# A change to a kernel

A Trainium2 kernel in raw Bass. Each change is traced through the code before it is run; then its result is given, and at the end why.

## The inputs

From the reference program:

~~~python
D_MODEL = 1024
BATCH = 1
SEQ = 2048
DEPTH = 1
DEC_BATCH = 8
DEC_SEQ = 1
PAST_LEN = 4096
PAGE_SIZE = 128
HEAD_DIM = 64
CONV_WIDTH = D_MODEL // 4
CONV_K = 3
FOX_WIDTH = D_MODEL // 2
FOX_HEADS = FOX_WIDTH // HEAD_DIM
MEM_WIDTH = D_MODEL // 4
MEM_HEADS = MEM_WIDTH // HEAD_DIM
MEM_LEN = 256
MIX_WIDTH = CONV_WIDTH + FOX_WIDTH + MEM_WIDTH
D_FF = -(-8 * D_MODEL // (3 * 256)) * 256
Q_BLOCK = 128
EPS = 1e-6
IN_SIZES = (CONV_WIDTH, CONV_WIDTH, CONV_WIDTH, FOX_WIDTH, FOX_WIDTH, FOX_WIDTH, FOX_HEADS, MEM_WIDTH)
IN_WIDTH = sum(IN_SIZES)
kernel_name = "hymba_conv_fox_memory_decode_step"
_drawn_inputs = setup_inputs
def setup_inputs(seed: int = 0) -> dict:
    key = jax.random.key(seed)
    ks = jax.random.split(key, 24)
    n_pages = PAST_LEN // PAGE_SIZE
    n_pool = (DEC_BATCH * n_pages * 5) // 4
    f32 = jnp.float32
    nrm = lambda k, shape, s=1.0: jax.random.normal(k, shape, f32) * s
    page_table = jax.random.permutation(ks[0], n_pool)[:DEC_BATCH * n_pages].reshape(DEC_BATCH, n_pages).astype(jnp.int32)
    return {
        "x_prompt": nrm(ks[1], (BATCH, SEQ, D_MODEL)),
        "x_sample": nrm(ks[2], (DEC_BATCH, DEC_SEQ, D_MODEL)),
        "mem_prompt": nrm(ks[3], (BATCH, MEM_LEN, D_MODEL)),
        "cache_k": nrm(ks[4], (DEPTH, n_pool, PAGE_SIZE, FOX_HEADS, HEAD_DIM)),
        "cache_v": nrm(ks[5], (DEPTH, n_pool, PAGE_SIZE, FOX_HEADS, HEAD_DIM)),
        "cache_logf": jax.nn.log_sigmoid(2.0 + nrm(ks[6], (DEPTH, n_pool, PAGE_SIZE, FOX_HEADS), 1.0)),
        "state_conv": nrm(ks[7], (DEPTH, DEC_BATCH, CONV_K - 1, CONV_WIDTH)),
        "cache_mem_k": nrm(ks[8], (DEPTH, DEC_BATCH, MEM_LEN, MEM_HEADS, HEAD_DIM)),
        "cache_mem_v": nrm(ks[9], (DEPTH, DEC_BATCH, MEM_LEN, MEM_HEADS, HEAD_DIM)),
        "page_table": page_table,
        "norm1_g": 1.0 + nrm(ks[10], (DEPTH, D_MODEL), 0.1),
        "w_in": nrm(ks[11], (DEPTH, D_MODEL, IN_WIDTH), D_MODEL ** -0.5),
        "b_f": 2.0 + nrm(ks[12], (DEPTH, FOX_HEADS), 0.5),
        "conv_w": nrm(ks[13], (DEPTH, CONV_K, CONV_WIDTH), CONV_K ** -0.5),
        "mem_norm_g": 1.0 + nrm(ks[14], (DEPTH, D_MODEL), 0.1),
        "w_mem_kv": nrm(ks[15], (DEPTH, D_MODEL, 2 * MEM_WIDTH), D_MODEL ** -0.5),
        "out_norm_g": 1.0 + nrm(ks[16], (DEPTH, MIX_WIDTH), 0.1),
        "w_out": nrm(ks[17], (DEPTH, MIX_WIDTH, D_MODEL), MIX_WIDTH ** -0.5),
        "norm2_g": 1.0 + nrm(ks[18], (DEPTH, D_MODEL), 0.1),
        "w_gate": nrm(ks[19], (DEPTH, D_MODEL, D_FF), D_MODEL ** -0.5),
        "w_up": nrm(ks[20], (DEPTH, D_MODEL, D_FF), D_MODEL ** -0.5),
        "w_down": nrm(ks[21], (DEPTH, D_FF, D_MODEL), D_FF ** -0.5),
        "final_norm_g": 1.0 + nrm(ks[22], (D_MODEL,), 0.1),
    }
def setup_inputs(seed=0):
    import zlib
    import numpy as np
    out = dict(_drawn_inputs(seed))
    spreads = {}
    factors = {}
    for name, (base, spread) in spreads.items():
        noise = np.random.default_rng([zlib.crc32(name.encode()), seed]).standard_normal(out[name].shape)
        drawn = base * np.exp(spread * noise) if base else spread * noise
        out[name] = __import__('jax').numpy.asarray(drawn.astype(out[name].dtype))
    for name, factor in factors.items():
        out[name] = (out[name] * factor).astype(out[name].dtype)
    return out
~~~

## The kernel

This version passes the check below. Parts that the changes do not touch are left out, as marked.

~~~python
import itertools
from collections import namedtuple
from contextlib import ExitStack, contextmanager
import concourse.bass as bass
from concourse import mybir
F32 = mybir.dt.float32
F32R = mybir.dt.float32r
I32 = mybir.dt.int32
U32 = mybir.dt.uint32
ALU = mybir.AluOpType
ACT = mybir.ActivationFunctionType
AX = mybir.AxisListType
# ... lines 13 to 15 left out
P = 128
D = 1024
SEQ = 2048
HD = 64
CW = 256
FW = 512
MW = 256
FH = FW // HD
MH = MW // HD
MEM = 256
DB = 8
PAGES = 32
D_FF = 2816
DT = D // P
# ... lines 30 to 32 left out
PAIRS = FT // 2
# ... lines 34 to 115 left out
def project_all(nc, c, io, scratch, dec, shared, common, key_pages, last_page, first_head, y_first):
    W = 428
    NB = 6
    RAWS, SPLIT, XS, OUTS, KEYS = 3, 5, 5, 4, 4
    SPLIT_BEFORE, LOAD_BEFORE = 4, 6
    GATE0 = FCOL - (NB - 1) * W
    FIRST, SECOND = (1, 2, 3, 4, 0, 5), (5, 1, 2, 3, 4, 0)
    LOADED = FIRST + SECOND[1:]
# ... lines 124 to 143 left out
        cols = w_cols(item)
# ... lines 145 to 148 left out
        half, k, grp, j = n // 48, n // 8 % NB, n // 4 % 2, n % 4
# ... lines 150 to 156 left out
        half, _, grp, _, _ = step_of(n)
        return [0, 1] if half == 2 else [8 * half + 4 * grp + k for k in range(4)]
    def banks_at(n):
        half, cb, _, _, _ = step_of(n)
# ... lines 161 to 210 left out
    with ExitStack() as ctx:
        sb, psum = alloc(ctx, nc)
        h_hi = (c.halves[:].rearrange("p (d t) -> p d t", d=DT // 2), sb("h_hi", [P, DT // 2, 8 * P], F32R))
        h_lo = sb("h_lo", [P, DT, 8 * P], F32R)
        at = RAWS * 2 * W
        raw = common[:, 0:at].rearrange("p (r n) -> p r n", r=RAWS)
        hi, lo = sb("w_hi", [P, SPLIT, 2 * W], F32R), sb("w_lo", [P, SPLIT, 2 * W], F32R)
# ... lines 218 to 229 left out
        head_of, before = sb("head_of", [P, FH]), sb("tile_before", [P, NT, FH])
        g_tok = sb("gate_logits", [P, NT, FH])
        low, soft = sb("gate_low", [P, P]), sb("gate_soft", [P, P])
# ... lines 233 to 263 left out
        with stage(nc, names) as (block, s):
# ... lines 265 to 284 left out
            def sample_block(n):
                if 0 <= n < 48:
                    half, b, grp, j, _ = step_of(n)
# ... lines 288 to 291 left out
            def _(sp):
                def load_unit(u):
                    src = io.x_sample if u == SAMPLE else io.x_prompt[(u - TILE0) * P:(u - TILE0 + 1) * P, :] if u < MEM0 else io.mem_prompt[(u - MEM0) * P:(u - MEM0 + 1) * P, :]
# ... lines 295 to 297 left out
                def load_item(item):
# ... lines 299 to 301 left out
                    src = (w_in if item < 4 * len(LOADED) else w_mem)[:, d0:d0 + 2, w_cols(item)]
# ... lines 303 to 341 left out
                for g in range(2):
                    half = io.page_table[4 * g:4 * g + 4, :].rearrange("b n -> (b n)").unsqueeze(1)
                    sp.dma_start(c.page_index[:, g:g + 1], half.bitcast(U32)).then_inc(s.tables, 16)
                done = 0
# ... lines 346 to 401 left out
            def _(pool):
# ... lines 403 to 431 left out
                done = 0
# ... lines 433 to 453 left out
            def _(act):
# ... lines 455 to 468 left out
                def turned_hi(u, half):
                    k = job_index[u, half]
                    src = ps_t[:, k % 2, :]
# ... lines 472 to 478 left out
                def evacuate(n):
                    half, b, _, _, _ = step_of(n)
                    for k, t in enumerate(tiles_at(n)):
                        e = evacuated_by[n, k]
                        src = ps[:, banks_at(n)[k], :]
# ... lines 484 to 493 left out
                def store_group(n):
                    _, b, _, _, _ = step_of(n)
                    for k, t in enumerate(tiles_at(n)):
                        e = evacuated_by[n, k]
                        act.wait_ge(s.evac, e)
                        src, sem = out[:, (e - 1) % OUTS, :], stored[(e - 1) % OUTS]
# ... lines 500 to 570 left out
            def _(dve):
# ... lines 572 to 584 left out
                def turned_lo(u, half):
                    k = job_index[u, half]
                    src = ps_t[:, k % 2, :]
# ... lines 588 to 622 left out
                def link(ins):
# ... lines 624 to 626 left out
                own = c.ident[0:DB, 0:DB].unsqueeze(2).to_broadcast([DB, DB, FH])
                finish_constants(dve, c, soft, s)
                done = 0
                for n in steps():
# ... lines 631 to 646 left out
                    if n == CUM_AT + 2:
# ... lines 648 to 650 left out
                        for g in range(2):
                            added = dve.tensor_tensor(page_cum[:, g], page_cum[:, g], ps_t[:, 1, g * FH:(g + 1) * FH].unsqueeze(1).to_broadcast([P, P, FH]),
# ... lines 653 to 703 left out
            def _(pe):
# ... lines 705 to 733 left out
                for n in steps():
# ... lines 735 to 739 left out
                    half, b, grp, j, item = step_of(n)
# ... lines 741 to 852 left out
def attend(nc, c, a, io, scratch, dec, key_of, cache, last_page, y_first, first_root):
    LAG = 3
    BANKS = 3
# ... lines 856 to 859 left out
    for own, work in attention_phases():
# ... lines 861 to 863 left out
        for after, item in work:
# ... lines 865 to 920 left out
        part, at = row_cols(head, i)
# ... lines 922 to 947 left out
    with ExitStack() as ctx:
# ... lines 949 to 955 left out
        with stage(nc, names) as (block, s):
            q_in, k_in, v_in = (s.q0, s.q1), (s.k0, s.k1), (s.v0, s.v1)
            conv_in = (s.conv_in0, s.conv_in1)
            q_copied = (s.q_copied1, s.q_copied2, s.q_copied3)
            page_in, stored, row_stored = (s.page0, s.page1, s.page2), c.chunk_stored, c.row_stored
# ... lines 961 to 991 left out
            def _(sp):
# ... lines 993 to 1036 left out
                done = 0
# ... lines 1038 to 1239 left out
            def _(act):
# ... lines 1241 to 1243 left out
                def exps(piece):
# ... lines 1245 to 1249 left out
                    for r, i in enumerate(piece.rows):
                        out = probs(piece.head, i, 0, (i + 1) * P if fox else MEM)
                        src = out if fox else ps_s[:, piece_index[piece] % 2, r * MEM:(r + 1) * MEM]
# ... lines 1253 to 1255 left out
                for n in range(SLOTS_ALL):
# ... lines 1257 to 1272 left out
                    for item in items_at(n):
                        if isinstance(item, Turn):
                            act.wait_ge(s.in_turned, turn_index[item] + 1)
                            src = ps_t[:, bank_of[item], :]
# ... lines 1277 to 1322 left out
            def _(dve):
                waited = set()
                def lows(piece):
# ... lines 1326 to 1343 left out
                    low = a.low[:, parity, i:i + 1] if piece.last else a.first_low[:, i:i + 1]
# ... lines 1345 to 1347 left out
                for n in range(SLOTS_ALL):
                    for item in items_at(n - 1):
                        if isinstance(item, Turn):
                            src = ps_t[:, bank_of[item], :]
# ... lines 1352 to 1396 left out
def combine(nc, c, io, scratch, dec, first, y_first, first_root, stock, lead):
# ... lines 1398 to 1402 left out
    FIRST = 6
# ... lines 1404 to 1411 left out
    def turned_columns(k):
        if k == SAMP:
            return [(COLUMNS[-1] + half * WIDTHS[-1] + PROMPT[-1], half * SHARE, (half + 1) * SHARE) for half in range(2)]
        split = min(max(STARTS[-1] + PROMPT[-1] - k * P, 0), P)
        return [(k * P + t0 + shift, t0, t1) for shift, t0, t1 in ((0, 0, split), (SHARE, split, P)) if t0 < t1]
    def turned_stores(k):
        return 16 * sum(len(turned_columns(j)) for j in range(k % 2, k + 1, 2))
    with ExitStack() as ctx:
        sb, psum = alloc(ctx, nc)
        xn, gain_t = sb("x_normed", [P, D]), c.gain_t
# ... lines 1422 to 1434 left out
        at = 0
        rows, at = stock[:, at:at + PW], at + PW
        own, at = stock[:, at:at + 4 * MW].rearrange("p (r i n) -> p r i n", r=2, i=2), at + 4 * MW
        state, at = stock[:, at:at + 3 * CW].rearrange("p (k n) -> p k n", k=3), at + 3 * CW
        weighted, at = stock[:, at:at + 3 * CW].rearrange("p (k n) -> p k n", k=3), at + 3 * CW
        own_head, at = stock[:, at:at + MW], at + MW
        pick = stock[:, at:at + DB * DB].rearrange("p (a b) -> p a b", a=DB)
        at = S1 * PART
        fox_rows, at = stock[:, at:at + FW], at + FW
        new_value, at = stock[:, at:at + FW], at + FW
        last, at = stock[:, at:at + 2 * CW], at + 2 * CW
        last_u, at = stock[:, at:at + CW], at + CW
        u = stock[:, at:at + 3 * CW].rearrange("p (k n) -> p k n", k=3)
        at = PARTS_END
# ... lines 1449 to 1454 stand in the diff
        ss, rstd = sb("sum_squares", [P, N, 3]), sb("rstd", [P, N, 3])
        sm, ones_8 = sb("sums", [P, NS + NM]), sb("ones_8", [P, DB])
        small, wide = sb("small", [P, 2, FH]), sb("wide", [P, DB, FH])
        h_out = sb("h_turned", [P, 2, DT, P])
        ps_t, ps_y = psum("ps_turned", [P, 2, BLK]), psum("ps_y", [P, 2, D])
# ... lines 1460 to 1470 stand in the diff
                if d in IN_RESIDUAL:
                    return x[:, d - 3, :]
# ... lines 1473 to 1476 left out
            def _(sp):
# ... lines 1478 to 1500 left out
                def residual_rows(k):
                    if k >= 3:
                        sp.wait_ge(stored[k % 3], 16 * (k // 3))
                        sp.wait_ge(s.x_normed, k - 2)
# ... lines 1505 to 1508 left out
                def store(k):
                    sp.wait_ge(s.res, k + 1)
                    sp.dma_start(scratch.x1[k * P:k * P + rows_of(k), :], x[0:rows_of(k), k % 3, :]).then_inc(c.last_x if k == SAMP else stored[k % 3], 16)
                def store_turned(k):
                    sp.wait_ge(s.h_made, 2 * k + 2)
                    for at, t0, t1 in turned_columns(k):
                        sp.dma_start(scratch.h2t.rearrange("(d p) t -> p d t", p=P)[:, :, at:at + t1 - t0],
# ... lines 1516 to 1521 stand in the diff
                for parity in range(2):
                    sp.wait_ge(c.row_stored[parity], 16 * (DB // 2))
# ... lines 1524 to 1534 left out
                sp.dma_start(gain_t[:], io.norm2_g.rearrange("l (d p) -> p (l d)", p=P), allow_slow_non_contiguous=True).then_inc(s.gain_t_in, 16)
                sp.dma_start(rows[0:DB, :], scratch.samp).then_inc(s.s_in, 16)
                sp.dma_start(fox_rows[0:DB, :], scratch.samp_fox).then_inc(s.s_in, 16)
                sp.dma_start(state[0:DB, 0:2, :], io.state_conv.rearrange("l b k c -> (l b) k c")).then_inc(s.s_in, 16)
                sp.dma_start(last[0:PAD, :], scratch.proj[SEQ:SEQ + PAD, CW:3 * CW]).then_inc(s.s_in, 16)
                for k in range(N):
                    if k + 3 < NT:
                        tile(k + 3)
                    if k >= 1:
# ... lines 1544 to 1549 stand in the diff
                        sp.wait_ge(s.w_lo, DT)
                        sp.dma_start(mem_v, io.cache_mem_v.rearrange("l b (t p) h d -> p (l b) t (h d)", p=P)).then_inc(s.v_in, 16)
                    if k == FIRST + ROUNDS + 1:
                        sp.wait_ge(s.m_made, ROUNDS)
                        for g in range(2):
                            sp.dma_start(first[:, g], gate_up_weights(io, g)).then_inc(s.ahead, 16)
                    if k == SAMP - 3:
                        sp.wait_ge(s.s_row, 1)
                        sp.wait_ge(s.s_stored, 32)
                        for slot in range(2):
                            sp.wait_ge(h_stored[slot], 48)
                        load_tokens(sp, scratch, stock, 0, s.tokens_in, s.tokens_in)
                    if k == FIRST:
                        sp.wait_ge(s.state_done, 1)
                        sp.dma_start(io.new_conv_s.rearrange("b k c -> b k c"), state[0:DB, 1:3, :]).then_inc(s.s_stored, 16)
                        sp.wait_ge(s.last_done, 1)
                        sp.dma_start(io.new_conv, last_u[0:PAD, :]).then_inc(s.s_stored, 16)
# ... lines 1567 to 1572 stand in the diff
                    sp.wait_ge(h_stored[k % 2], turned_stores(k))
                sp.wait_ge(s.s_stored, 32)
                sp.wait_ge(s.ahead, 32)
                sp.wait_ge(s.tokens_in, 64)
            @block.gpsimd
            def _(pool):
                def token_sums(k):
                    if k == N - 2:
                        pool.wait_ge(s.tokens_in, 64)
                        pool.wait_ge(s.s_stored, 32)
                        pool.wait_ge(s.s_row, 1)
                        pool.tensor_tensor(parts[:, S1], parts[:, S3], parts[:, A22], ALU.add).then_inc(s.tok_step, 1)
                    elif k == N - 1:
                        pool.wait_ge(s.tok_step, 1)
                        pool.tensor_tensor(parts[:, S2], parts[:, S1], parts[:, A11], ALU.subtract).then_inc(s.tok_step, 1)
                        pool.tensor_tensor(parts[:, S3], parts[:, A11], parts[:, S3], ALU.subtract)
                def ahead_combos(g, half):
                    b11, b12, b21, b22 = weight_blocks(first[:, g])
                    t = {name: (combos, combos_second)[g][:, SLOT[name]] for name in ("t1", "t2", "t3", "t4")}
# ... lines 1592 to 1598 stand in the diff
                        pool.wait_ge(s.t_step, 2 * g + 1)
                        pool.tensor_tensor(t["t2"], b22, t["t1"], ALU.subtract).then_inc(s.t_step, 1)
                        pool.wait_ge(s.t_step, 2 * g + 2)
                        pool.tensor_tensor(t["t4"], b21, t["t2"], ALU.subtract)
                def conv(k):
# ... lines 1604 to 1607 left out
                    pool.tensor_tensor(u, ch[k % 2][:, :, 0:CW], ch[k % 2][:, :, CW:2 * CW], ALU.mult).then_inc(s.conv_step, 1)
# ... lines 1609 to 1662 left out
            def _(act):
# ... lines 1664 to 1669 left out
                def square(k):
                    if k == SAMP:
                        act.wait_ge(s.s_row, 1)
# ... lines 1673 to 1678 left out
                    for m, (at, width) in enumerate(groups):
                        done = act.activation(junk[:, at:at + width], y[k % 3][:, at:at + width], ACT.Square, accum_out=ss[:, k, m:m + 1])
                    done.then_inc(s.squared, 1)
                def turned_hi(k):
                    for j in range(2):
                        act.wait_ge(s.turned, 2 * k + j + 1)
# ... lines 1685 to 1690 stand in the diff
                    if k >= 1:
                        act.wait_ge(s.h_turned, 2 * k)
                    act.activation(xn[0:n, :], x[0:n, k % 3, :], ACT.Square, accum_out=ss_x[0:n, k:k + 1]).then_inc(s.x_squared, 1)
                    act.wait_ge(s.x_rstd, k + 1)
                    act.activation(xn[0:n, :], x[0:n, k % 3, :], ACT.Copy, scale=rstd_x[0:n, k:k + 1]).then_inc(s.x_normed, 1)
# ... lines 1696 to 1702 left out
                for k in range(1, N):
# ... lines 1704 to 1706 left out
                    else:
                        act.wait_ge(s.tokens_in, 64)
# ... lines 1709 to 1714 stand in the diff
                act.activation(xn[0:DB, :], x[0:DB, SAMP % 3, :], ACT.Square, accum_out=sample_squares[0:DB])
            @block.vector
            def _(dve):
                links = [0]
                def link(ins):
                    links[0] += 1
                    ins.then_inc(s.link, 1)
                    dve.wait_ge(s.link, links[0])
# ... lines 1723 to 1725 left out
                def normalise(k):
# ... lines 1727 to 1732 left out
                    for m, (at, width) in enumerate(groups):
                        done = dve.scalar_tensor_tensor(out=yn[:, at:at + width], in0=y[k % 3][:, at:at + width], scalar=root[:, m:m + 1],
                                                        in1=gain[:, at:at + width], op0=ALU.mult, op1=ALU.mult)
                    done.then_inc(s.normed, 1)
# ... lines 1737 to 1746 left out
                def turned_x(k):
                    n = rows_of(k)
                    if k == 0:
# ... lines 1750 to 1759 stand in the diff
                    return ap.rearrange("p (h d) -> p h d", d=HD)
                def on_own(source, count, out):
                    mask = c.ident[0:DB, 0:DB].unsqueeze(2).to_broadcast([DB, DB, count])
                    link(dve.tensor_tensor(wide[0:DB, :, 0:count], source.rearrange("p (b h) -> p b h", b=DB), mask, ALU.mult))
                    link(dve.tensor_reduce(out, wide[0:DB, :, 0:count].rearrange("p b h -> p h b"), AX.X, ALU.add))
                def sample_sums():
                    dve.tensor_reduce(sm[:, 0:NS], dec.scores.rearrange("p (b n h) -> p b h n", b=DB, n=PAGES), AX.X, ALU.add)
                    dve.tensor_tensor(sm[:, NS:].rearrange("p (b h) -> p b h", b=DB), mem[:, :, 0, :], mem[:, :, 1, :], ALU.add).then_inc(s.summed, 1)
                def sample_conv():
                    dve.wait_ge(s.s_in, 64)
                    dve.wait_ge(s.conv_w_in, 48)
                    dve.tensor_tensor(last_u[0:PAD, :], last[0:PAD, 0:CW], last[0:PAD, CW:], ALU.mult).then_inc(s.last_done, 1)
                    dve.tensor_tensor(state[0:DB, 2, :], rows[0:DB, CW:2 * CW], rows[0:DB, 2 * CW:3 * CW], ALU.mult).then_inc(s.state_done, 1)
                    dve.wait_ge(s.state_done, 1)
                    for back in range(3):
                        done = dve.tensor_tensor(weighted[0:DB, back, :], state[0:DB, 2 - back, :], conv_w[0:DB, back, :], ALU.mult)
# ... lines 1776 to 1797 left out
                def sample_row():
# ... lines 1799 to 1803 left out
                    dve.tensor_tensor(by_head(at[:, CW + FW:D]), by_head(ps_s[0:DB, 0, :]), dec.r_mem[0:DB, :].unsqueeze(2).to_broadcast([DB, MH, HD]),
                                      ALU.mult).then_inc(s.s_row, 1)
# ... lines 1806 to 1812 left out
                for k in range(N):
                    if k >= 1:
                        split(k)
                    if 1 <= k < N - 1:
                        normalise(k + 1)
                    if k >= 1:
# ... lines 1819 to 1824 stand in the diff
                        sample_conv()
                    if k == 4:
                        sample_inverse()
# ... lines 1828 to 1833 left out
                dve.wait_ge(s.lead_hi, 1)
                dve.tensor_tensor(h_first[:, 1], parts[:, A11, :, 0:WIDTHS[0]], h_first[:, 0].bitcast(F32), ALU.subtract).then_inc(s.lead_lo, 1)
                dve.wait_ge(s.lead_hi, 2)
# ... lines 1837 to 1914 left out
WIDTHS = (344, 344, 340)
PROMPT = (344, 344, 336)
BASES = (0, 344, 688)
STARTS = (0, 688, 1376)
COLUMNS = (0, 688, 1376)
# ... lines 1920 to 1922 left out
ORDER = ("b11", "t2", "t3", "t1", "b21", "t4", "b22")
SLOT = {"t2": 0, "t3": 1, "t1": 2, "t4": 3}
BASE = ({"b21": 4, "b22": 5}, {"b11": 4, "b21": 5, "b22": 6})
TOKENS = SEQ + DB
PART = DT // 2 * max(WIDTHS)
PARTS_END = 6 * PART
# ... lines 1929 to 1934 stand in the diff
    return stock[:, 0:PARTS_END].rearrange("p (i d t) -> p i d t", i=6, d=DT // 2)
def first_operands(halves):
    h, n = DT // 2, WIDTHS[0]
# ... lines 1938 to 1941 left out
def sample_halves(halves):
    at = DT // 2 * (WIDTHS[0] + P)
    return halves[:, at:at + 2 * DT * DB].rearrange("p (s d t) -> p s d t", s=2, d=DT)
def sample_tail(stock):
    at = PARTS_END + 2 * DT * P
# ... lines 1947 to 1950 left out
    first, at = 8, 8 + 2 * j * P
# ... lines 1952 to 1954 left out
def load_tokens(sp, scratch, stock, sc, first_in, others_in):
    n, part = WIDTHS[sc], token_parts(stock)
    src = scratch.h2t.rearrange("(d p) t -> p d t", p=P)
    for dst, d, half in ((A11, 0, 0), (S3, 0, 1), (A22, DT // 2, 1), (A12, DT // 2, 0)):
        at = COLUMNS[sc] + half * n
# ... lines 1960 to 1970 left out
def run_pieces(sc):
    lo, hi = BASES[sc], BASES[sc] + PROMPT[sc]
# ... lines 1973 to 1975 left out
    at = PILE * BLK
# ... lines 1977 to 1985 left out
def gate_up(nc, c, io, scratch, raw, stock, lead):
    SC, ITEMS, M = len(WIDTHS), 2 * PAIRS, len(ORDER)
    N = SC * ITEMS
    W = max(WIDTHS)
    H = DT // 2
    with ExitStack() as ctx:
        sb, psum = alloc(ctx, nc)
        h_first, base_first = first_operands(c.halves)
        h_rest = sb("h_hi", [P, M - 1, H, W], F32R), sb("h_lo", [P, M - 1, H, W], F32R)
        tail_x, tail_h, tail_root, tail_squares = sample_tail(stock)
        first = stock[:, 12 * FW + 5 * D - 2 * W:12 * FW + 5 * D].rearrange("p (b t) -> p b t", b=2)
        part, combo = token_parts(stock), weight_combos(stock)
        w0_hi, w0_lo = sb("w0_hi", [P, M - 1, H, P], F32R), sb("w0_lo", [P, M - 1, H, P], F32R)
        w_hi, w_lo = (w0_hi, sb("w1_hi", [P, M, H, P], F32R)), (w0_lo, sb("w1_lo", [P, M, H, P], F32R))
        u2 = sb("u2", [P, 2, W])
        act_out, sil = [lead[:, 4 * k * W:4 * (k + 1) * W].rearrange("p (a t) -> p a t", a=4) for k in range(2)]
        u3 = lead[:, 8 * W:9 * W]
        combos_second = second_combos(lead)
        last_out = last_results(stock)
# ... lines 2005 to 2013 stand in the diff
                return WIDTHS[g // ITEMS]
            def is_up(g):
# ... lines 2016 to 2020 left out
            def stored_before(q):
                return 16 * sum(len(run_pieces(k // PAIRS)) for k in range(q))
            def all_but_sample(g):
                return PROMPT[g // ITEMS]
            def done(g, name):
                return M * g + ORDER.index(name) + 1
# ... lines 2027 to 2032 left out
            def h_part(m, low, n):
                return h_rest[low][:, m - 1, :, 0:n] if m else h_first[:, low, :, 0:n]
# ... lines 2035 to 2039 left out
            def s_combo(eng, sc, name):
                n = WIDTHS[sc]
                x = [part[:, i, :, 0:n] for i in range(6)]
                step = 4 * sc - 4
                if name == "s1":
                    eng.wait_ge(s.h_in, 48 * sc)
                    eng.wait_ge(s.a11_in, 16 * sc)
                    eng.tensor_tensor(x[S1], x[S3], x[A22], ALU.add).then_inc(s.s_step, 1)
                elif name == "s2":
                    eng.wait_ge(s.s_step, step + 1)
                    eng.tensor_tensor(x[S2], x[S1], x[A11], ALU.subtract).then_inc(s.s_step, 1)
                elif name == "s3":
                    eng.wait_ge(s.s_step, step + 2)
# ... lines 2053 to 2059 stand in the diff
                def weights(g):
                    if g >= N:
                        return
                    if g >= 3:
                        sp.wait_ge(s.b_lo, g - 2)
# ... lines 2065 to 2078 stand in the diff
                sp.wait_ge(c.last_x, 16)
                sp.dma_start(tail_x[0:DB * DT, :], scratch.x1[SEQ:TOKENS, :].rearrange("t (d n) -> (t d) n", d=DT)).then_inc(s.tail_in, 16)
                sp.wait_ge(s.tail_rooted, 1)
                sp.dma_start(scratch.root, tail_squares[0:DB]).then_inc(s.root_out, 16)
                for g in range(N):
                    if g == 1:
                        sp.wait_ge(s.root_out, 16)
                        sp.dma_start(tail_root, scratch.root.rearrange("t o -> o t").to_broadcast([P, DB])).then_inc(s.root_in, 16)
                    if g == 3:
                        sp.wait_ge(s.tail_step, 2)
                        h2t = scratch.h2t.rearrange("(d p) t -> p d t", p=P)
                        for half in range(2):
                            at = COLUMNS[-1] + half * WIDTHS[-1] + PROMPT[-1]
                            sp.dma_start(h2t[:, :, at:at + SHARE], tail_h[:, :, half * SHARE:(half + 1) * SHARE]).then_inc(s.tail_out, 16)
# ... lines 2093 to 2096 left out
                    if g % ITEMS == 2 and g // ITEMS + 1 < SC:
                        tokens(g // ITEMS + 1)
                    if g == 2 * ITEMS + 9:
# ... lines 2100 to 2105 stand in the diff
                        for p, at, t, n in run_pieces(g // ITEMS):
                            dst = scratch.act_c[0:3, p, :, j, at:at + n].rearrange("m p t -> p m t")
                            sp.dma_start(dst, sums_of(g)[:, :, t:t + n]).then_inc(s.sum_stored, 16)
                        for p, at, t, n in run_pieces(g // ITEMS):
                            dst = scratch.act_c[3:7, p, :, j, at:at + n].rearrange("m p t -> p m t")
                            sp.dma_start(dst, out_of(g)[:, :, t:t + n]).then_inc(s.stored, 16)
                        if g // ITEMS == SC - 1:
                            sp.dma_start(scratch.act_s[:, j].rearrange("p s (a t) -> p (s a) t", a=2),
                                         act_out[:, :, all_but_sample(g):width(g)]).then_inc(s.s_stored, 16)
                sp.wait_ge(s.stored, stored_before(N // 2 - 1))
                sp.wait_ge(s.sum_stored, stored_before(N // 2 - 1))
                sp.wait_ge(s.s_stored, 16 * (PAIRS - 1))
                sp.wait_ge(s.ahead, 16 * (PILE + 1))
            @block.gpsimd
            def _(pool):
# ... lines 2121 to 2127 left out
                    pool.tensor_tensor(t["t1"], b12, b11, ALU.subtract).then_inc(s.t_step, 1)
# ... lines 2129 to 2133 left out
                def base_lo(g):
# ... lines 2135 to 2139 left out
                    b, hi, lo = raw[:, g % 2], w_hi[g % 2], w_lo[g % 2]
# ... lines 2141 to 2160 left out
            def _(act):
# ... lines 2162 to 2173 left out
                def base_hi(g):
# ... lines 2175 to 2181 left out
                    hi, b, at, last = w_hi[g % 2], raw[:, g % 2], BASE[g % 2]["b21"], BASE[g % 2]["b22"]
# ... lines 2183 to 2232 left out
            def _(dve):
# ... lines 2234 to 2245 left out
                def base_lo(g):
# ... lines 2247 to 2250 left out
                    if g == 0:
                        dve.tensor_tensor(w_lo[0][:, at], raw[:, 0, H:DT, 0:P], w_hi[0][:, at].bitcast(F32), ALU.subtract).then_inc(s.b_first, 1)
# ... lines 2253 to 2261 stand in the diff
                    dve.wait_ge(s.done, done(g, name))
                    dve.tensor_tensor(dst, base, product(g, name), ALU.add).then_inc(read, 1)
                    if is_up(g):
                        dve.wait_ge(read, g + 1)
                        dve.wait_ge(s.silu, 4 * q + {3: 1, 0: 2, 1: 3, 2: 4}[which])
                        dve.tensor_tensor(dst, dst, sil[:, which, 0:n], ALU.mult).then_inc(s.quarter, 1)
                def act_sums(g, which):
# ... lines 2269 to 2271 left out
                    dve.wait_ge(s.quarter, 4 * q + {0: 2, 1: 3, 2: 4}[which])
# ... lines 2273 to 2322 left out
                    dve.tensor_tensor(u2[:, b, 0:n], u2[:, b, 0:n], product(g, "t1"), ALU.add).then_inc(s.u4, 1)
# ... lines 2324 to 2347 left out
            def _(pe):
                for g in range(N):
# ... lines 2350 to 2355 left out
                    for m, name in enumerate(ORDER):
                        if g == 0 and m in (1, 2):
                            pe.wait_ge(s.t2_lo if m == 1 else s.t_lo, 1)
# ... lines 2359 to 2361 left out
                            pe.wait_ge(s.d_lo, 1)
                        if g == 1 and name == "t2":
                            pe.wait_ge(s.t_lo, 2)
# ... lines 2365 to 2371 stand in the diff
                        if m == 0 and g >= 2:
                            pe.wait_ge(s.c12, g - 1)
                        if m >= 1:
# ... lines 2375 to 2377 left out
                        h_hi, h_lo = h_part(m, 0, n), h_part(m, 1, n)
                        for d in range(H):
                            a_hi, a_lo = all_hi[:, d, :], all_lo[:, d, :]
                            pe.matmul(acc, a_hi, h_hi[:, d, :], start=d == 0, stop=False)
                            pe.matmul(acc, a_hi, h_lo[:, d, :], start=False, stop=False)
                            mm = pe.matmul(acc, a_lo, h_hi[:, d, :], start=False, stop=d == H - 1)
                        mm.then_inc(s.done, 1)
def down(nc, c, io, scratch, common, stock):
    MS, TILES, SLOTS_W, STAGES, BANKS = len(PASSES), PAIRED // P, 14, 3, 5
# ... lines 2387 to 2401 left out
    with ExitStack() as ctx:
# ... lines 2403 to 2413 left out
        at = PARTS_END + 7 * max(WIDTHS)
# ... lines 2415 to 2421 left out
        with stage(nc, names) as (block, s):
# ... lines 2423 to 2440 left out
            def segments(a, p):
                found = []
                for r, base in enumerate(BASES):
                    lo, hi = max(p * P, base), min((p + 1) * P, base + PROMPT[r])
# ... lines 2445 to 2575 left out
            def _(act):
# ... lines 2577 to 2607 left out
                for n in range(N):
# ... lines 2609 to 2611 left out
                    if n == 1:
                        act.wait_ge(s.s_sum, 1)
                        act.wait_ge(s.zeroed, 1)
                        for k in range(3):
                            done = act.activation(parts[:, k, :, 0, :], samp_raw[:, :, k], ACT.Copy)
# ... lines 2617 to 2641 left out
            def _(dve):
# ... lines 2643 to 2650 left out
                def accumulate(n):
# ... lines 2652 to 2657 left out
                    for a, e, op in ADDED[PASSES[m]]:
                        to = acc[:, a, p, e * BLK:(e + 1) * BLK]
                        done = dve.tensor_tensor(to, to, ps[:, n % BANKS, :], op)
# ... lines 2661 to 2673 left out
                for n in range(N):
# ... lines 2675 to 2680 left out
                    if n == 1:
                        dve.wait_ge(s.s_hi, 1)
                        for k in range(3):
                            done = dve.tensor_tensor(parts[:, k, :, 1, :], samp_raw[:, :, k], parts[:, k, :, 0, :].bitcast(F32), ALU.subtract)
# ... lines 2685 to 2706 left out
            def _(pe):
# ... lines 2708 to 2719 left out
                for n in range(N):
# ... lines 2721 to 2740 left out
                    for e in sample_units(n - 1):
                        pe.wait_ge(s.folded, 1)
                        pe.wait_ge(s.s_row, e + 1)
                        if e == 1:
                            pe.wait_ge(s.s_res, 1)
                        pe.matmul(ps[0:DB, FOLD, :], fold[0:PAIR, :], rows[0:PAIR, :], start=True, stop=True).then_inc(s.s_fold, 1)
def decoder_step(nc, io):
# ... lines 2748 to 2754 stand in the diff
    value_pages = io.cache_v.rearrange("l n r h d -> (l n) r (h d)")
    with ExitStack() as whole:
        sb, _ = alloc(whole, nc)
        ident, minus_half = sb("ident", [P, P]), sb("minus_half", [P, 1])
        common, stock = sb("common", [P, 4 * D]), sb("stock", [P, 12 * FW + 5 * D])
# ... lines 2760 to 2763 left out
        lead = kept_sb("lead", [P, LEAD])
        early = whole.enter_context(ExitStack())
        early_sb, _ = alloc(early, nc)
        y_first, first_root = lead[:, 0:D], early_sb("first_root", [P, 3])
        c = group(halves=halves, gain_t=gain_t, ident=ident, minus_half=minus_half, ident_r=early_sb("ident_r", [P, P], F32R), causal_r=early_sb("causal_r", [P, P], F32R),
# ... lines 2769 to 2775 left out
                  chunk_stored=tuple(whole.enter_context(nc.semaphore(f"chunk_stored{k}")) for k in range(NT // QCH)),
                  row_stored=tuple(whole.enter_context(nc.semaphore(f"row_stored{k}")) for k in range(2)),
# ... lines 2778 to 2821 left out
def kernel(**inputs):
# ... lines 2823 to 2827 left out
    for name in _INS:
# ... lines 2829 to 2832 left out
        io[name] = nc.dram_tensor(f"in_{name}", a.shape, mybir.dt.from_np(a.dtype), kind="ExternalInput").ap()
    for name, shape in _OUTS.items():
        io[name] = nc.dram_tensor(f"out_{name}", shape, F32, kind="ExternalOutput").ap()
# ... lines 2836 to 2847 left out
~~~

## The check

Each version is built for the chip and then run in the instruction-level simulator with its race detector on. The run must end, and the outputs must be finite and agree with the reference within bounds. A version can fail by a data race, a semaphore race, a deadlock, NaN or inf, wrong values, a read of memory that it has not written, or a refusal by the build. The simulator fills memory that was never written with NaN and refuses most reads of bytes that still belong to an earlier tile. The race detector takes semaphore waits and drains, with what follows from them, as order. Queue order serves between TensorE's matmuls and transposes, except in the row-tile case below; on another engine it does not order a compute instruction's write after an earlier compute instruction's read, whatever the distance. It also counts as data races, when nothing orders them, two engines on one PSUM bank and 32-partition quadrant, reads included; two matmuls from different row tiles of one tiling mode into one bank and quadrant; and two Pool instructions in which different Q7 cores both read or both write the same 16 partitions, the cores being counted from each operand's start partition. A wait on an engine's compute instruction covers its earlier compute instructions. Most reads of SBUF or PSUM bytes last written under another tensor's name are refused, padding included.

## Change 1, to the kernel above

~~~diff
--- before.py
+++ after.py
@@ -1449,6 +1449,8 @@
         gate, at = stock[:, at:at + 2 * CW].rearrange("p (k n) -> p k n", k=2), at + 2 * CW
         ch_second = stock[:, at:at + 6 * CW].rearrange("p (k n) -> p k n", k=3)
         ch = (sb("conv_c_h", [P, 3, 2 * CW])[:], ch_second)
+        lows = [at.bitcast(F32R).rearrange("p (d t) -> p d t", d=DT)
+                for at in (lead[:, D:2 * D], lead[:, 2 * D:3 * D], ch[0].rearrange("p k n -> p (k n)")[:, 0:D])]
         total_u = sb("conv_sum", [P, CW])
         conv_w = stock[:, PARTS_END + 2 * DT * P:PARTS_END + 2 * DT * P + 3 * CW].rearrange("p (k n) -> p k n", k=3)
         parts, combos = token_parts(stock), weight_combos(stock)
@@ -1460,11 +1462,16 @@
         ps_m, ps_s = psum("ps_m", [P, 2, MW]), psum("ps_s", [P, 2, MW])
         names = ("w_in0 w_in1 w_in2 w_in3 w_hi w_lo gains conv_w_in conv_in0 conv_in1 y_in0 y_in1 y_in2 x_in0 x_in1 x_in2 st0 st1 st2 "
                  "conv conv_step squared var rstd normed turned y_hi y_lo made res "
-                 "ahead h_st0 h_st1 gain_t_in x_squared x_var x_rstd x_normed h_turned h_made s_in v_in own_step state_done zeroed picked summed all_sum inverted m_made masked added link s_conv s_row last_done s_stored tokens_in tok_step t_step lead_hi lead_lo")
+                 "ahead h_st0 h_st1 gain_t_in x_squared x_var x_rstd x_normed h_turned h_made s_in v_in own_step state_done zeroed picked summed all_sum inverted m_made masked added link s_conv s_row last_done s_stored low_hi low_made low_st0 low_st1 low_st2 tokens_in tok_step t_step lead_hi lead_lo")
         with stage(nc, names) as (block, s):
             w_in = (s.w_in0, s.w_in1, s.w_in2, s.w_in3)
             conv_in, y_in, x_in = (s.conv_in0, s.conv_in1), (s.y_in0, s.y_in1, s.y_in2), (s.x_in0, s.x_in1, s.x_in2)
+            low_stored = (s.low_st0, s.low_st1, s.low_st2)
             stored, h_stored = (s.st0, s.st1, s.st2), (s.h_st0, s.h_st1)
+            def low_at(k):
+                return 2 if k == LOW_TILES[-1] else k % 2
+            def low_stores(k):
+                return 16 * sum(len(turned_columns(j)) for j in LOW_TILES if j <= k and low_at(j) == low_at(k))
             def y_part(k, low, d0, d1):
                 return sample_y[:, low, d0:d1] if k == SAMP else y_halves[:, k % 2, low, d0:d1]
             def raw_at(d):
@@ -1516,6 +1523,11 @@
                                      h_out[:, k % 2, :, t0:t1]).then_inc(h_stored[k % 2] if k < N - 2 else c.last_h, 16)
                 for d in IN_RESIDUAL:
                     weight(d)
+                def store_low(k):
+                    sp.wait_ge(s.low_made, LOW_TILES.index(k) + 1)
+                    for at, t0, t1 in turned_columns(k):
+                        sp.dma_start(scratch.h2t_low.rearrange("(d p) t -> p d t", p=P)[:, :, at:at + t1 - t0],
+                                     lows[low_at(k)][:, :, t0:t1].bitcast(F32)).then_inc(low_stored[low_at(k)], 16)
                 for chunk in range(NT // QCH):
                     sp.wait_ge(c.chunk_stored[chunk], 16 * (FH + MH))
                 sp.wait_ge(c.conv_stored, 16 * (CONVS - 1))
@@ -1544,6 +1556,8 @@
                         store(k - 1)
                         if k >= 3:
                             store_turned(k - 3)
+                        if k - 3 in LOW_TILES:
+                            store_low(k - 3)
                         if k + 2 < N:
                             residual_rows(k + 2)
                     if k == 3:
@@ -1567,6 +1581,8 @@
                 store_turned(N - 3)
                 store_turned(N - 2)
                 store(SAMP)
+                for k in LOW_TILES[-3:]:
+                    sp.wait_ge(low_stored[low_at(k)], low_stores(k))
                 for slot in range(3):
                     sp.wait_ge(stored[slot], 16 * ((NT - slot + 2) // 3))
                 for k in (N - 4, N - 3):
@@ -1592,7 +1608,8 @@
                     if half == 0:
                         pool.wait_ge(s.ahead, 32)
                         if g:
-                            pool.wait_ge(s.summed, 1)
+                            for k in LOW_TILES[-3:-1]:
+                                pool.wait_ge(low_stored[low_at(k)], low_stores(k))
                         pool.tensor_tensor(t["t1"], b12, b11, ALU.subtract).then_inc(s.t_step, 1)
                         pool.tensor_tensor(t["t3"], b22, b12, ALU.subtract)
                     else:
@@ -1685,6 +1702,11 @@
                         if k >= 2 and j == 0:
                             act.wait_ge(s.made, k - 1)
                         act.activation(y_part(k, 0, 4 * j, 4 * j + 4), turned_rows(k, j), ACT.Copy).then_inc(s.y_hi, 1)
+                def low_hi(k):
+                    act.wait_ge(s.h_made, 2 * k + 2)
+                    if k - 2 in LOW_TILES and low_at(k - 2) == low_at(k):
+                        act.wait_ge(low_stored[low_at(k)], low_stores(k - 2))
+                    act.activation(lows[low_at(k)], h_out[:, k % 2], ACT.Copy).then_inc(s.low_hi, 1)
                 def normalise_x(k):
                     n = rows_of(k)
                     act.wait_ge(s.res, k + 1)
@@ -1709,6 +1731,8 @@
                         act.activation(h_first[:, 0], parts[:, A11, :, 0:WIDTHS[0]], ACT.Copy).then_inc(s.lead_hi, 1)
                         act.wait_ge(s.ahead, 32)
                         act.activation(base_first[:, 0], weight_blocks(first[:, 0])[0], ACT.Copy).then_inc(s.lead_hi, 1)
+                    if k - 3 in LOW_TILES:
+                        low_hi(k - 3)
                     normalise_x(k - 1)
                 act.wait_ge(s.res, N)
                 act.wait_ge(s.h_turned, 2 * (N - 1))
@@ -1750,10 +1774,16 @@
                         dve.wait_ge(s.gain_t_in, 16)
                     if k >= 2:
                         dve.wait_ge(h_stored[k % 2], turned_stores(k - 2))
+                    if k - 2 in LOW_TILES:
+                        dve.wait_ge(s.low_made, LOW_TILES.index(k - 2) + 1)
                     for j in range(2):
                         dve.wait_ge(s.h_turned, 2 * k + j + 1)
                         dve.tensor_tensor(h_out[:, k % 2, 4 * j:4 * j + 4, 0:n], ps_t[:, j, 0:4 * n].rearrange("p (d t) -> p d t", d=4),
                                           gain_t[:, 4 * j:4 * j + 4].unsqueeze(2).to_broadcast([P, 4, n]), ALU.mult).then_inc(s.h_made, 1)
+                def low(k):
+                    dve.wait_ge(s.low_hi, LOW_TILES.index(k) + 1)
+                    at = lows[low_at(k)]
+                    dve.tensor_tensor(at, h_out[:, k % 2], at.bitcast(F32), ALU.subtract).then_inc(s.low_made, 1)
                 mem = dec.mem_scores[:].rearrange("p (b t h) -> p b t h", b=DB, t=2)
                 heads = [DB, FH, HD]
                 def by_head(ap):
@@ -1819,6 +1849,8 @@
                         residual(k - 1)
                     if k >= 2:
                         turned_x(k - 2)
+                    if k - 3 in LOW_TILES:
+                        low(k - 3)
                     if k == 1:
                         sample_sums()
                     if k == 3:
@@ -1929,6 +1961,8 @@
 A11, A12, S3, A22, S1, S2 = range(6)
 LAST_STORES = 16
 LEAD = 9 * max(WIDTHS)
+LOW_TILES = tuple(range(STARTS[1] // P, (STARTS[2] + PROMPT[2] - 1) // P + 1))
+LOADED = ((), (0, 4, 5), (0, 4))
 def second_combos(lead):
     return lead[:, D:D + 2 * DT * P].rearrange("p (c d n) -> p c d n", c=4, d=DT // 2)
 def token_parts(stock):
@@ -2005,9 +2039,13 @@
         ps = psum("ps_gate_up", [P, 8, BLK])
         source_of = (A11, S2, S3, S1, A12, A22, S2)
         names = ("w_in0 w_in1 t_step t_made t_hi t_lo b_hi b_lo d_lo a11_in h_in s_step h_hi h_lo b_first done p1 u2 u3 u4 c22 c11 c21 c12 silu "
-                 "quarter summed act stored sum_stored s_stored ahead t2_hi t2_lo tail_in tail_var tail_rooted root_out root_in tail_turned tail_step tail_out")
+                 "quarter summed act stored sum_stored s_stored ahead t2_hi t2_lo low_in0 low_in4 low_in5 tail_in tail_var tail_rooted root_out root_in tail_turned tail_step tail_out")
         with stage(nc, names) as (block, s):
             w_in = (s.w_in0, s.w_in1)
+            low_in = {0: s.low_in0, 4: s.low_in4, 5: s.low_in5}
+            def low_count(sc, m):
+                own = sum(1 for k in range(m + 1) if sc == SC - 1 or k not in LOADED[sc])
+                return own - 1 if sc == 0 else low_count(sc - 1, M - 1) + own
             def source(sc, m):
                 return part[:, source_of[m] if sc or m < M - 1 else A11, :, 0:WIDTHS[sc]]
             def width(g):
@@ -2053,7 +2091,7 @@
                     eng.tensor_tensor(x[S3], x[A11], x[S3], ALU.subtract).then_inc(s.s_step, 1)
                 else:
                     eng.wait_ge(s.s_step, step + 3)
-                    eng.wait_ge(s.h_lo, M * sc + 1)
+                    eng.wait_ge(s.h_lo, low_count(sc, 1))
                     eng.tensor_tensor(x[S2], x[A12], x[S2], ALU.subtract).then_inc(s.s_step, 1)
             @block.sync
             def _(sp):
@@ -2065,14 +2103,20 @@
                     sp.wait_ge(s.d_lo, g - 1)
                     sp.dma_start(raw[:, g % 2], gate_up_weights(io, g)).then_inc(w_in[g % 2], 16)
                 def tokens(sc):
-                    sp.wait_ge(s.h_lo, M * sc - 1)
+                    sp.wait_ge(s.h_lo, low_count(sc - 1, M - 1))
                     if sc == SC - 1:
                         sp.wait_ge(c.last_h, LAST_STORES)
                         sp.wait_ge(s.tail_out, 32)
                     load_tokens(sp, scratch, stock, sc, s.a11_in, s.h_in)
+                def token_lows(sc, m):
+                    n, half, d = PROMPT[sc], 1 if m == 5 else 0, 0 if m == 0 else H
+                    at = COLUMNS[sc] + half * WIDTHS[sc]
+                    sp.wait_ge(s.done, M * (ITEMS * sc - 1) + m + 1)
+                    src = scratch.h2t_low.rearrange("(d p) t -> p d t", p=P)[:, d:d + H, at:at + n]
+                    sp.dma_start(h_part(m, 1, n).bitcast(F32), src).then_inc(low_in[m], 16)
                 def down_ahead():
                     pile, acts, _ = down_buffers(stock)
-                    sp.wait_ge(s.h_lo, M * SC - 1)
+                    sp.wait_ge(s.h_lo, low_count(SC - 1, M - 1))
                     for j in range(PILE):
                         sp.dma_start(pile[:, j, :], down_rows(io.w_down)[:, 0, j, 0:BLK]).then_inc(s.ahead, 16)
                     sp.dma_start(acts[0], scratch.act_c[KEPT.index(PASSES[0]), 0]).then_inc(s.ahead, 16)
@@ -2100,6 +2144,9 @@
                         sp.wait_ge(s.stored, stored_before(2 * PAIRS))
                         sp.wait_ge(s.sum_stored, stored_before(2 * PAIRS))
                         down_ahead()
+                    if g % ITEMS == ITEMS - 1 and g // ITEMS + 1 < SC:
+                        for m in LOADED[g // ITEMS + 1]:
+                            token_lows(g // ITEMS + 1, m)
                     if is_up(g) and g < N - 1:
                         j = g % ITEMS // 2
                         sp.wait_ge(s.act, g // 2 + 1)
@@ -2253,9 +2300,12 @@
                         dve.wait_ge(c.last_x, 16)
                     dve.tensor_tensor(w_lo[g % 2][:, last], raw[:, g % 2, H:DT, P:2 * P], w_hi[g % 2][:, last].bitcast(F32), ALU.subtract).then_inc(s.d_lo, 1)
                 def tokens_lo(sc, m):
-                    n = WIDTHS[sc]
+                    if m in LOADED[sc] and sc < SC - 1:
+                        return
+                    cols = slice(PROMPT[sc] if m in LOADED[sc] else 0, WIDTHS[sc])
                     dve.wait_ge(s.h_hi, M * sc + m)
-                    dve.tensor_tensor(h_part(m, 1, n), source(sc, m), h_part(m, 0, n).bitcast(F32), ALU.subtract).then_inc(s.h_lo, 1)
+                    hi, lo = [h_part(m, low, WIDTHS[sc])[:, :, cols] for low in range(2)]
+                    dve.tensor_tensor(lo, source(sc, m)[:, :, cols], hi.bitcast(F32), ALU.subtract).then_inc(s.h_lo, 1)
                 def quarter(g, name, base, which, read):
                     n, b, q = width(g), g % 2, g // 2
                     dst = (out_of(g) if is_up(g) else sil)[:, which, 0:n]
@@ -2365,7 +2415,10 @@
                         if g == 1 and name == "b22":
                             pe.wait_ge(s.d_lo, 2)
                         if i == 0 and (sc or m):
-                            pe.wait_ge(s.h_lo, M * sc + m)
+                            pe.wait_ge(s.h_lo, low_count(sc, m))
+                            if m in LOADED[sc]:
+                                pe.wait_ge(s.h_hi, M * sc + m)
+                                pe.wait_ge(low_in[m], 16 * sc if m < 5 else 16)
                         if g == 1 and name == "t3":
                             pe.wait_ge(s.tail_in, 16)
                             pe.transpose(product_bank(g, name)[:, BLK - DB * DT:], tail_x[0:DB * DT, :], c.ident[0:DB * DT, 0:DB * DT]).then_inc(s.tail_turned, 1)
@@ -2748,7 +2801,7 @@
     def dram(name, shape):
         return nc.dram_tensor(name, shape, F32, kind="Internal").ap()
     scratch = group(proj=io.proj, samp=io.samp, neg_cum=dram("neg_cum", (FH, SEQ)), conv=dram("conv", (CONVS * P, CW)), fox=dram("fox", (SEQ, FW)), mem=dram("mem", (SEQ, MW)),
-                    samp_fox=dram("samp_fox", (DB, FW)), x1=dram("x1", (TOKENS, D)), h2t=dram("h2_turned", (D, TOKENS)),
+                    samp_fox=dram("samp_fox", (DB, FW)), x1=dram("x1", (TOKENS, D)), h2t=dram("h2_turned", (D, TOKENS)), h2t_low=dram("h2_turned_low", (D, TOKENS)),
                     act_c=dram("act_combined", (len(PASSES), PAIRED // P, P, PAIRS, P)), act_s=dram("act_sample", (P, PAIRS, 2, DB)), root=dram("sample_root", (DB, 1)))
     last_page = io.cache_k.shape[1] - 1
     key_pages = io.cache_k.rearrange("l n r h d -> (l n) r (h d)")
~~~

### Trace

**Step 1. Hunks in order.**
- combine buffers: `lows`, three F32R views: `lead[:, D:2D]`, `lead[:, 2D:3D]`, the first D words of `ch[0]`.
- combine names: `low_hi low_made low_st0..2`, with helpers `low_at` and `low_stores`.
- sync: `store_low`, called at `k - 3 in LOW_TILES`; three final waits.
- Pool `ahead_combos`: for g=1, `summed` is replaced by two `low_stored` waits.
- ScalarE: `low_hi(k)`, called before `normalise_x(k - 1)`.
- VectorE: an extra `low_made` wait in `turned_x`; `low(k)` after `turned_x(k - 2)`.
- Globals `LOW_TILES` and `LOADED`.
- gate_up: `low_in0/4/5`, `low_count`, new `h_lo` thresholds in `s_combo`, `tokens` and `down_ahead`; `token_lows` and its call; a shorter `tokens_lo`; new PE waits.
- DRAM: `h2t_low` (D, TOKENS).

**Step 2. Tiles and columns.** STARTS[1]//128 = 5 and (1376+336-1)//128 = 13, so `LOW_TILES` is 5..13. With N = 17 the last call is at k=16, tile 13. Columns equal tokens below 1712. Pass 1 needs columns 688..1375 (tiles 5..10). Pass 2 loads only half 0, 336 columns, 1376..1711 (up to tile 13). Tile 13 splits at 48 into two pieces, so 32 increments, and `low_stores(13)` is 32. Every DRAM column that is loaded is written first.

**Step 3. Slots.** Odd tiles 5, 7, 9, 11 use slot 1, even tiles 6, 8, 10, 12 slot 0, tile 13 slot 2. `low_hi(7)` waits `low_stores(5)` = 16 on slot 1. `low_hi(13)` skips the wait since tile 11 is in another slot; slot 2 has no earlier low. `lead` has 9*344 = 3096 words, so 3D = 3072 fits. `ch[0]` has 1536 words, so D fits. The comprehension's `at` does not leak.

**Step 4. Is `h_out` overwritten early?** `low(k)` reads `h_out[:, k % 2]`; the next writer is `turned_x(k+2)`. That now waits `low_made` for k. For k=5: `low(5)` is issued in VectorE iteration 8 and `turned_x(7)` in iteration 9. At the end, `low(13)` is in iteration 16 and `turned_x(15)` can only follow the loop. No self-deadlock. ScalarE's read precedes `low_hi`, which `low` awaits. VectorE's read of its own `h_out` is ordered through `h_made` → ScalarE → `low_hi`, so the lack of same-engine read-after-write safety noted by the Trainium skill on VectorE does not bite.

**Step 5. In-place subtraction.** `low` writes `at` and reads `at.bitcast(F32)`, identical patterns. A two-input fp32 op has no two-port mode, by the Trainium skill's VectorE page, so halves are not streamed out of step. SBUF inputs all start at partition 0.

**Step 6. Removed wait on `summed`.** It guarded `second_combos(lead)` against the reduce over `dec.scores`; 32*8*8 = 2048 words would match lead's D..3D. Now ScalarE writes that range first. `low_hi(5)` waits `h_made >= 12`, incremented by VectorE in iteration 7; `sample_sums` is at k=1, and a wait on an engine's compute instruction covers its earlier compute instructions. Pool then waits for the stores of tiles 11 and 12, which are the last users of both lead slots. Ordered, transitively including `summed`.

**Step 7. `ch[0]` reuse.** ScalarE writes it for tile 13 after `h_made >= 28`, from `turned_x(13)` in VectorE iteration 15. `normalise(15)` was issued in iteration 14 and needs the squares of y tile 15, including its convolution columns. The conv's last reads therefore should precede. The conv's own waits are left out; the printed chain `squared` → `normed` points the right way.

**Step 8. Deadlock in combine?** At iteration k VectorE waits for `low_hi(k-3)`, which needs `h_made` from iteration k-1. ScalarE's following `normalise_x(k-1)` needs `res` from earlier in VectorE's iteration k. At k=16 ScalarE first waits `tokens_in` 64, issued by sync at k=13 after `s_row`; `square(SAMP)` already needs `s_row` before `normalise(16)` in iteration 15. No cycle. Sync's `store_low(12)` is at k=15. Pool's call site of `ahead_combos(1, 0)` is left out; were it ahead of a needed conv it would hang, but no printed line shows that. Sync ends by waiting slots 1, 0 and 2 in full, so neither `conv_c_h` nor DRAM is left in flight.

**Step 9. `h_lo` counts.** Pass 0: m, ending 6. Pass 1 increments for m = 1, 2, 3, 6 only: 7, 8, 9, 9, 9, 10. Pass 2 increments for all seven: 11..17. `tokens(1)` waits 6, `tokens(2)` 10, `down_ahead` 17, all reached. `s_combo` waits 7 in pass 1 and 12 in pass 2, each being `tokens_lo(sc, 1)`, the earlier reader of S2.

**Step 10. Are A11, A12 or A22 overwritten while ScalarE still reads them?** VectorE no longer reads them for the loaded lows in pass 1. `h_lo` 10 comes from `tokens_lo(1, 6)`, which waits `h_hi >= 13`, and this covers ScalarE's earlier reads. Closed.

**Step 11. `token_lows`.** ITEMS = 22. At g=21 sync waits `done` 7*21+m+1 = 148, 152, 153: the last PE reads of that low operand in pass 0. Source: m=0 is d 0..3 half 0, m=4 is d 4..7 half 0, m=5 is d 4..7 half 1, matching A11, A12, A22. At g=43 m=0 and 4 load 336 columns; VectorE fills 336..339, disjoint bytes. Does sync's wait starve PE at g=21? The store of g=19 was issued in iteration 19; the g=21 store only affects later work. weights() waits run behind completed splits. No cycle is seen.

**Step 12. PE waits.** Loaded m wait `h_hi` 7*sc+m explicitly, plus `low_in[m]` 16 then 32, and 16 for m=5. In pass 2, `h_lo` also covers the four sample columns. The second DMA on a semaphore is issued after `done`, which followed the first wait, so increments do not mix.

**Step 13. Legality.** DMA endpoints are both bitcast to F32, so no cast on a HWDGE queue. The bytes were rounded by VectorE's F32R output, hence the matmul sees the same low value as before. Whether the builder demands an F32R-typed producer of an F32R matmul operand is something the Trainium skill does not say. No new SBUF tensor is added; eight semaphores are.

**Step 14. Weighing.** No fault follows from the printed lines. The riskiest new access is ScalarE's write over `lead`, closed by `act.wait_ge(s.h_made, 2 * k + 2)`, and its later reuse by Pool, closed by the two `low_stored` waits. Remaining doubt lies in Pool's unseen schedule and the operand typing. The forecast is a pass.

Verdict before the run: it passes the check (chance of passing: 80 in 100).

### Result

The version passed the check. It also gave the right result on a Trainium2 chip.

## Why change 1 passed

A near version produced NaN or inf:

~~~text
NonfiniteError: h2_turned_low has 40960 nan elements, 23.25581395348837%
~~~

From that version to this one:

~~~diff
--- before.py
+++ after.py
@@ -1472,7 +1472,5 @@
                 return 2 if k == LOW_TILES[-1] else k % 2
             def low_stores(k):
-                return 16 * sum(len(low_columns(j)) for j in LOW_TILES if j <= k and low_at(j) == low_at(k))
-            def low_columns(k):
-                return [(at, t0, t1) for at, t0, t1 in turned_columns(k) if at >= COLUMNS[1]]
+                return 16 * sum(len(turned_columns(j)) for j in LOW_TILES if j <= k and low_at(j) == low_at(k))
             def y_part(k, low, d0, d1):
                 return sample_y[:, low, d0:d1] if k == SAMP else y_halves[:, k % 2, low, d0:d1]
@@ -1528,5 +1526,5 @@
                 def store_low(k):
                     sp.wait_ge(s.low_made, LOW_TILES.index(k) + 1)
-                    for at, t0, t1 in low_columns(k):
+                    for at, t0, t1 in turned_columns(k):
                         sp.dma_start(scratch.h2t_low.rearrange("(d p) t -> p d t", p=P)[:, :, at:at + t1 - t0],
                                      lows[low_at(k)][:, :, t0:t1].bitcast(F32)).then_inc(low_stored[low_at(k)], 16)
@@ -2420,4 +2418,5 @@
                             pe.wait_ge(s.h_lo, low_count(sc, m))
                             if m in LOADED[sc]:
+                                pe.wait_ge(s.h_hi, M * sc + m)
                                 pe.wait_ge(low_in[m], 16 * sc if m < 5 else 16)
                         if g == 1 and name == "t3":
~~~

The easiest place to break is the first tile of the lows, which straddles a pass boundary. `LOW_TILES` starts at 688 // 128 = 5. Tile 5 holds tokens 640 to 767, and for it `turned_columns` returns one piece, (640, 0, 128), because its split is at 1712 and not at 688. Pass 1 loads `h2t_low` from column 688, so columns 688 to 767 depend on that piece. `for at, t0, t1 in turned_columns(k):` in `store_low` writes all of it; the 48 columns below 688 are written and simply never loaded.

The near version kept only pieces with `at >= COLUMNS[1]`. Since 640 < 688, tile 5's whole piece was dropped and 80 needed columns were never written. The message fits: one `token_lows(1, m)` load covers 128 × 4 × 344 = 176128 elements, and 128 × 4 × 80 = 40960 of them is 23.2558%. It is a half 0 load, likely m = 0, the first issued; the message names only the tensor.

`low_stores` counts the same list, so every wait on `low_stored` matches its stores. The deciding rule comes from the check and the code: memory never written holds NaN, and every loaded column must lie in a stored piece.

The trace in hindsight. The forecast was right. Step 2 decided it: pass 1 needs tiles 5..10, and "Every DRAM column that is loaded is written first". It did not single out tile 5 as straddling 688, where the near version broke. Step 6's match of `dec.scores` to `lead`, step 7's convolution reads and step 8's Pool schedule rested on left-out lines; the passing run found no race or deadlock there. On step 13's doubt it shows only this case: the build accepted these F32R operands filled by a DMA from the Internal `h2t_low` through an F32 view.

To carry over. When a change stores tiles to DRAM for a later load that starts inside a tile, check the boundary tile: a filter on a piece's start column can drop a piece whose tail is still needed.
